# A change to a kernel

A Trainium2 kernel in Tile. Each change is traced through the code before it is run; then its result is given, and at the end why.

## The inputs

From the reference program:

~~~python
D_MODEL = 1024
BATCH = 1
SEQ = 1024
DEPTH = 1
DEC_BATCH = 1
DEC_SEQ = 4096
PAST_LEN = 128
ATTN_WIDTH = D_MODEL // 2
HYENA_WIDTH = D_MODEL - ATTN_WIDTH
HEAD_DIM = 64
N_HEADS = ATTN_WIDTH // HEAD_DIM
DILATED_PATTERNS = ((128, 1), (512, 4), (2048, 16))
HYENA_ORDER = 2
SHORT_CONV_WIDTH = 3
FILTER_EMB_DIM = 33
FILTER_HIDDEN = 64
FILTER_FAST_DECAY_PCT = 0.3
FILTER_SLOW_DECAY_PCT = 1.5
FILTER_DECAY_TARGET = 1e-2
PROJ_WIDTH = 4 * ATTN_WIDTH + (HYENA_ORDER + 2) * HYENA_WIDTH
LN_EPS = 1e-5
RMS_EPS = 1e-6
NEG_INF = -1e30
kernel_name = 'hymba_hyena_dilated_alibi_deepnorm_encoder'
_first_inputs = setup_inputs
_narrow_inputs = setup_inputs
~~~

The reference program's inputs, by name, type and shape:

~~~text
x_prompt: float32 [1, 1024, 1024]
x_sample: float32 [1, 4096, 1024]
w_in: float32 [1, 1024, 4096]
conv_w: float32 [1, 3, 1536]
conv_b: float32 [1, 1536]
filt_w1: float32 [1, 33, 64]
filt_b1: float32 [1, 64]
filt_w2: float32 [1, 64, 64]
filt_b2: float32 [1, 64]
filt_w3: float32 [1, 64, 64]
filt_b3: float32 [1, 64]
filt_freq: float32 [1, 3, 64]
filt_w4: float32 [1, 64, 2048]
hyena_d: float32 [1, 2, 512]
attn_norm_g: float32 [1, 512]
hyena_norm_g: float32 [1, 512]
w_out: float32 [1, 1024, 1024]
ln_g: float32 [1, 1024]
ln_b: float32 [1, 1024]
~~~

## The kernel

This version passes the check below. Parts that the changes do not touch are left out, as marked.

~~~python
import math
from contextlib import ExitStack
import numpy as np
import concourse.bass as bass
import concourse.tile as tile
from concourse import mybir
F32 = mybir.dt.float32
F32R = mybir.dt.float32r
BF16 = mybir.dt.bfloat16
F16 = mybir.dt.float16
AF = mybir.ActivationFunctionType
ALU = mybir.AluOpType
AX = mybir.AxisListType
PSUM = bass.MemoryType.PSUM
DRAM = bass.MemoryType.DRAM
P = 128
D = 1024
C = 512
H = 8
HD = 64
NK = D // P
N1 = 64
# ... lines 23 to 29 stand in the diff
    b = x.view(np.uint32).astype(np.uint64)
    b = (b + 0x7FF + ((b >> 12) & 1)) & 0xFFFFF000
    return b.astype(np.uint32).view(np.float32)
def _hi_lo(x):
    x = np.asarray(x, np.float64)
# ... lines 35 to 55 left out
def _consts():
# ... lines 57 to 59 left out
    for nm, L in SEQS:
        NB = L // N1
        N = 2 * L
# ... lines 63 to 66 left out
        tb = L - tf
# ... lines 68 to 76 left out
        k1 = np.arange(N1)
        idx = ((2 * k1[None, None, :] + 1) * (NB * m1[:, None, None] + n2[None, :, None])) % (2 * N)
        ph = idx * (math.pi / N)
# ... lines 80 to 84 left out
        ph = idx * (math.pi / N)
# ... lines 86 to 90 left out
        k2 = np.arange(NB)
        th = 2 * math.pi * ((n2[:, None] * k2[None, :]) % NB) / NB
# ... lines 93 to 121 left out
    for pi, dil in enumerate(DILS):
        nr = 16 // dil
        j = np.arange(256)
        r, a = j // (256 // nr), j % (256 // nr)
        rel = np.abs((a * nr + r)[None, :] - 64 - q[:, None])
        for h in range(H):
            tab[h, pi] = np.where(rel <= HALF, rel * dil * 2.0 ** -(h + 1), MASKED)
    rel = np.abs((q % 64)[None, :] - (q // 2)[:, None])
    same = (q // 64)[None, :] == (q % 2)[:, None]
    for h in range(H):
        tabp[h] = np.where(same & (rel <= HALF), rel * 16 * 2.0 ** -(h + 1), MASKED)
    lay = lambda t: np.ascontiguousarray(t.reshape(H // 2, 2, 3, P, 256).transpose(0, 3, 1, 2, 4))
    cst["tab_s"] = lay(tab)
# ... lines 135 to 156 stand in the diff
        for i, (l, r) in enumerate(pairs):
            nc.tensor.matmul(out=out, lhsT=l, rhs=r, start=(i == 0), stop=(i == n - 1))
    def rnd(self, out, in_, eng="act", scale=1.0):
        if eng == "act":
            self.nc.scalar.activation(out, in_, AF.Copy, scale=scale)
        elif eng == "dve":
            self.nc.vector.tensor_scalar(out=out, in0=in_, scalar1=scale, scalar2=0.0, op0=ALU.mult, op1=ALU.add)
        else:
            self.nc.gpsimd.tensor_scalar(out=out, in0=in_, scalar1=scale, scalar2=0.0, op0=ALU.mult, op1=ALU.add)
    def rest(self, out, in_, hi, eng="dve"):
        e = self.nc.vector if eng == "dve" else self.nc.gpsimd
        e.tensor_tensor(out=out, in0=in_, in1=hi.bitcast(F32), op=ALU.subtract)
    def scratch(self, ctx):
        dp = self.pool(ctx, "dram", 1, DRAM)
        self.S = {}
        for nm, L in SEQS:
            NB = L // N1
            self.S[nm] = dict(
                L=L, NB=NB, A=L // 16,
                x=self.I["x_" + nm],
# ... lines 177 to 183 stand in the diff
                B=[dp.tile([2 * NB, N1, C], F32, name=f"B{i}_" + nm) for i in range(2)],
                z=[dp.tile([L, C], F32, name=f"z{i}_" + nm) for i in range(2)],
            )
    def globals_(self, ctx):
        nc = self.nc
        gp = self.pool(ctx, "glob")
        self.ident = gp.tile([P, P], F32, name="ident")
        nc.sync.dma_start(out=self.ident, in_=self.I["ident"])
        self.sgn = gp.tile([P, 1], F32, name="sgn")
        nc.sync.dma_start(out=self.sgn, in_=self.I["sgn"])
    def filters(self, ctx):
        nc = self.nc
        cp = self.pool(ctx, "f_c")
        wp = self.pool(ctx, "f_w", 2)
        pp = self.pool(ctx, "f_ps", 1, PSUM)
# ... lines 199 to 201 left out
        for w, nm, n in ((w1, "filt_w1", 33), (w2, "filt_w2", 64), (w3, "filt_w3", 64)):
# ... lines 203 to 213 left out
        for o in range(2):
            st = wp.tile([P, C], F32, name="h")
            for s in range(2):
                c0 = (2 * o + s) * C
# ... lines 218 to 227 left out
        def mlp(nm, c8, fh, fl):
            cur = wp.tile([P, 512], F32, name="mc", bufs=1)
            nc.sync.dma_start(out=cur[0:66], in_=self.I["zf_" + nm][:, c8 * 512:c8 * 512 + 512])
            for i, w in enumerate((w1, w2, w3)):
                ps = pp.tile([P, 512], F32, name="tap")
# ... lines 233 to 246 left out
                cur = wp.tile([P, 512], F32, name="mc", bufs=1)
# ... lines 248 to 255 left out
        for _ in mlp(*chunks[0], *fb[0]):
# ... lines 257 to 268 left out
        for ci, (nm, c8) in enumerate(chunks):
            S = self.S[nm]
            fh, fl = fb[ci % 2]
            nxt = mlp(*chunks[ci + 1], *fb[(ci + 1) % 2]) if ci + 1 < len(chunks) else iter(())
            for j in range(8):
# ... lines 274 to 281 left out
                for o in range(2):
                    ps = pp.tile([P, C], F32, name="tap")
# ... lines 284 to 286 left out
                    if n2 == 0:
                        dsk = wp.tile([P, C], F32, name="go%d" % o)[0:1]
                        nc.sync.dma_start(out=dsk, in_=self.I["hyena_d"][0, o:o + 1])
                        nc.vector.tensor_tensor(out=h[0:1], in0=h[0:1], in1=dsk, op=ALU.add)
                    hh = wp.tile([P, C], F32R, name="hhi")
                    hl = wp.tile([P, C], F32R, name="hlo")
                    self.rnd(hh, h)
                    self.rest(hl, h, hh, "pool" if o else "dve")
                    if prev is not None:
                        finish(prev)
                    prev = (S, o, n2, j % 2, hh, hl, d1h, d1l)
                    yield 1.3
                if j % 2 == 1:
                    next(nxt, None)
            for _ in nxt:
                pass
# ... lines 303 to 319 stand in the diff
            t = xp.tile([P, D], F32, name="xn", bufs=bufs)
            fn(t)
            xs.append(t)
        return xs
    def xT_steps(self, xtp, pp, xs, out, bufs):
# ... lines 325 to 327 left out
        for k0 in range(0, NK, m):
            ps = pp.tile([P, m, n], F32, name="xt")
            for i in range(m):
                for j, t in enumerate(xs):
                    nc.tensor.transpose(out=ps[:, i, j * P:(j + 1) * P], in_=t[:, (k0 + i) * P:(k0 + i + 1) * P],
                                        identity=self.ident)
# ... lines 334 to 340 left out
    def blocks(self, xp, xtp, px, all_loads, bx, bt):
        n = len(all_loads)
        xs = self.xT_load(xp, all_loads[0], bx)
        cur = []
        for _ in self.xT_steps(xtp, px, xs, cur, bt):
            pass
        xs = self.xT_load(xp, all_loads[1], bx) if n > 1 else None
        for g in range(n):
            nxt = []
# ... lines 350 to 354 left out
            cur = nxt
    def proj(self, out, pairs, steps=None):
        nc = self.nc
        for k, ops in enumerate(pairs):
            for i, (l, r) in enumerate(ops):
                nc.tensor.matmul(out=out, lhsT=l, rhs=r, start=(k == 0 and i == 0),
                                 stop=(k == len(pairs) - 1 and i == len(ops) - 1))
            if steps is not None and (k + 1) % (len(pairs) // self.nsteps) == 0:
                next(steps, None)
    def proj_hyena(self, ctx):
        nc = self.nc
        NCT = 12
        wp = self.pool(ctx, "a_w")
        stp = self.pool(ctx, "a_st", 1)
        xp = self.pool(ctx, "a_x")
        xtp = self.pool(ctx, "a_xt")
        tp = self.pool(ctx, "a_t", 2)
# ... lines 372 to 378 stand in the diff
            nc.sync.dma_start(out=cw[:, j], in_=self.I["conv_w"][0, j].rearrange("(k p) -> p k", p=P))
        nc.sync.dma_start(out=cb, in_=self.I["conv_b"][0].rearrange("(k p) -> p k", p=P))
        for nm, L in SEQS:
            S = self.S[nm]
            tail = tp.tile([P, NCT, 2], F32, name="tail")
            nc.vector.memset(tail, 0.0)
            BT = 256
            NBLK = L // BT
            loads = [[(lambda t, r=g * BT + j * P: nc.sync.dma_start(out=t, in_=S["x"][0, r:r + P])) for j in range(BT // P)]
                     for g in range(NBLK)]
            self.nsteps = 4
            for g, xx, steps in self.blocks(xp, xtp, px, loads, 3, 6):
# ... lines 391 to 397 stand in the diff
                    nc.gpsimd.tensor_scalar(out=W[:, 0:2], in0=tail[:, ct], scalar1=1.0, scalar2=0.0,
                                            op0=ALU.mult, op1=ALU.add)
                    nc.scalar.activation(W[:, 2:BT + 2], ps, AF.Copy)
                    nc.gpsimd.tensor_scalar(out=ntail[:, ct], in0=W[:, BT:BT + 2], scalar1=1.0, scalar2=0.0,
                                            op0=ALU.mult, op1=ALU.add)
                    acc = tp.tile([P, BT], F32, name="acc", bufs=3)
                    nc.gpsimd.tensor_scalar(out=acc, in0=W[:, 1:BT + 1], scalar1=cw[:, 1, ct:ct + 1],
                                            scalar2=cb[:, ct:ct + 1], op0=ALU.mult, op1=ALU.add)
                    nc.vector.scalar_tensor_tensor(out=acc, in0=W[:, 0:BT], scalar=cw[:, 0, ct:ct + 1], in1=acc,
                                                   op0=ALU.mult, op1=ALU.add)
                    nc.vector.scalar_tensor_tensor(out=acc, in0=W[:, 2:BT + 2], scalar=cw[:, 2, ct:ct + 1], in1=acc,
                                                   op0=ALU.mult, op1=ALU.add)
                    if ct % 2 == 0:
# ... lines 411 to 417 left out
                    us = tp.tile([P, 2, 2 * P], F32, name="us", bufs=2)
# ... lines 419 to 424 left out
                    cs = slice((ct - 1) * P, (ct + 1) * P)
                    if g == 0:
                        nc.sync.dma_start(out=S["u"][0:P - 1, cs], in_=us[1:P, 0])
                        j0 = 1
                    nc.sync.dma_start(out=S["u"][r0 + j0 * P:r0 + BT, cs].rearrange("(j p) c -> p j c", p=P),
                                      in_=us[:, j0:2])
                    yield 2.8
                tail = ntail
            la = tp.tile([P, NCT], F32, name="la")
            lb = tp.tile([P, NCT], F32, name="lb")
            nc.vector.tensor_tensor(out=la, in0=tail[:, :, 0], in1=cw[:, 0], op=ALU.mult)
            nc.vector.tensor_tensor(out=lb, in0=tail[:, :, 1], in1=cw[:, 1], op=ALU.mult)
# ... lines 437 to 442 stand in the diff
        stp = self.pool(ctx, "b_st", 1)
        xp = self.pool(ctx, "b_x")
        xtp = self.pool(ctx, "b_xt")
# ... lines 446 to 457 stand in the diff
                for s in range(P // n_a):
                    r, a0 = divmod(p0 + s * n_a, A)
                    out.append((slice(s * n_a, (s + 1) * n_a), r, slice(a0, a0 + n_a)))
                return out
            def ld(t, p0):
                for sl, r, a in pieces(p0):
                    nc.sync.dma_start(out=t[sl], in_=xr[r, a])
            BT = 256
            loads = [[(lambda t, p0=g * BT + j * P: ld(t, p0)) for j in range(BT // P)] for g in range(L // BT)]
            self.nsteps = 4
# ... lines 468 to 475 stand in the diff
                    nc.scalar.activation(qs, ps, AF.Copy)
                    dst = S["qT"] if c2 < 2 else S["kT"]
                    c0 = (c2 % 2) * 2 * P
                    nc.sync.dma_start(out=dst[c0:c0 + 2 * P, g * BT:(g + 1) * BT].rearrange("(i p) t -> p i t", p=P), in_=qs)
                    yield 5.3
# ... lines 481 to 498 stand in the diff
        tp = self.pool(ctx, "c_t", 2)
        pp = self.pool(ctx, "c_ps", 1, PSUM)
# ... lines 501 to 512 stand in the diff
            gate = S["u"][:, (n + 1) * C:(n + 2) * C]
            dst = S["z"][n]
            zr = src.rearrange("(m n) c -> m n c", n=NB)
            gr = gate.rearrange("(m n) c -> m n c", n=NB)
            dr = dst.rearrange("(m n) c -> m n c", n=NB)
            for k in M:
                nc.gpsimd.dma_start(out=M[k], in_=self.I[k + "_" + nm])
            for n2 in range(0, NB, 2):
                if n2 % 4 == 0:
                    dz = []
                    for k in ("h", "l"):
                        t = tp.tile([P, 4, P], F32R, name="cs" + k)
                        nc.gpsimd.dma_start(out=t, in_=self.I[f"dz{k}_{nm}"][:, n2:n2 + 4])
# ... lines 526 to 532 left out
                for j in range(2):
                    ps = pp.tile([P, C], F32, name="c1")
# ... lines 535 to 541 left out
            for s in range(NB):
# ... lines 543 to 574 left out
                pi = pp.tile([P, C], F32, name="c1")
# ... lines 576 to 585 left out
            for n2 in range(0, NB, 2):
# ... lines 587 to 589 left out
                        t = tp.tile([P, 8, 64], F32R, name="cs" + k)
# ... lines 591 to 595 left out
                for j in range(2):
                    b = tp.tile([P, C], F32, name="x", bufs=2)
# ... lines 598 to 600 left out
                    self.rnd(bh, b)
                    self.rest(bl, b, bh, "pool" if j else "dve")
                    ps = pp.tile([P, C], F32, name="c1")
                    jj = n2 % 8 + j
                    self.mm3(ps[0:64], [(i2[0][:, jj], bh), (i2[0][:, jj], bl), (i2[1][:, jj], bh)])
                    nc.vector.tensor_tensor(out=zo[:, j], in0=ps[0:64], in1=gt[:, j], op=ALU.mult)
                    yield 0.65
# ... lines 608 to 614 stand in the diff
            cur = []
            for r in range(ed):
# ... lines 617 to 625 stand in the diff
    def attention(self, ctx):
        nc = self.nc
        cp = self.pool(ctx, "t_c")
        sp = self.pool(ctx, "t_s", 2)
        pp = self.pool(ctx, "t_ps", 1, PSUM)
        CH = 1024
        Lm = max(L for _, L in SEQS)
        qs = [cp.tile([P, Lm], F32R, name=f"qs{i}") for i in range(2)]
        k1 = [cp.tile([P, Lm], F32R, name=f"k1{i}") for i in range(2)]
        k2 = cp.tile([P, Lm], F32R, name="k2")
        def load(nm, hp, c):
            S = self.S[nm]
            A = S["A"]
            b0 = 0 if S["L"] == Lm else hp * CH
            for i in range(2):
                h = 2 * hp + i
                top = slice(64 * i, 64 * i + 64)
                bot = slice(64 - 64 * i, 128 - 64 * i)
                cs = slice(b0 + c * CH, b0 + (c + 1) * CH)
                src = slice(c * CH, (c + 1) * CH)
                kst = sp.tile([P, CH], F32, name="kst", bufs=2)
                nc.sync.dma_start(out=kst[top], in_=S["kT"][h * HD:(h + 1) * HD, src])
                qst = sp.tile([P, CH], F32, name="qst", bufs=2)
                nc.sync.dma_start(out=qst[top], in_=S["qT"][h * HD:(h + 1) * HD, src])
                self.rnd(k1[i][top, cs], kst[top])
                self.rnd(k1[i][bot, cs], kst[top], "pool")
                self.rest(k2[top, cs], kst[top], k1[i][top, cs], "pool")
                qv = lambda t, p: t[p, b0:b0 + S["L"]].rearrange("p (a r) -> p r a", r=16)[:, c * CH // A:(c + 1) * CH // A]
                q3 = qst[top].rearrange("p (r a) -> p r a", a=A)
                self.rnd(qv(qs[i], top), q3, scale=-0.125)
                nc.vector.scalar_tensor_tensor(out=qv(qs[i], bot), in0=q3, scalar=-0.125,
                                               in1=qv(qs[i], top).bitcast(F32),
                                               op0=ALU.mult, op1=ALU.subtract)
        loads = []
        for nm, L in SEQS:
            for hp in range(H // 2):
                for c in range(L // CH):
                    loads.append((nm, hp, c))
        loads.reverse()
# ... lines 665 to 770 stand in the diff
            b = hist[-1 - LB] if len(hist) > LB else None
            c = hist[-1 - LC] if len(hist) > LC else None
            stage_a(st)
            if b:
                stage_b(b)
            stage_a2(st)
            stage_a3(st)
            if b:
# ... lines 779 to 791 stand in the diff
                stage_b2(hist[-k])
        for k in range(LC, 0, -1):
            stage_c(hist[-k])
    def output(self, ctx):
        nc = self.nc
        wp = self.pool(ctx, "o_w")
        stp = self.pool(ctx, "o_st", 2)
        tp = self.pool(ctx, "o_t", 2)
        pp = self.pool(ctx, "o_ps", 2, PSUM)
        ng = wp.tile([P, NK], F32, name="ng")
        nc.sync.dma_start(out=ng[:, 0:4], in_=self.I["attn_norm_g"][0].rearrange("(k p) -> p k", p=P))
        nc.sync.dma_start(out=ng[:, 4:8], in_=self.I["hyena_norm_g"][0].rearrange("(k p) -> p k", p=P))
        lng = wp.tile([P, D], F32, name="lng")
        lnb = wp.tile([P, D], F32, name="lnb")
        nc.sync.dma_start(out=lng, in_=self.I["ln_g"][0:1].to_broadcast([P, D]))
# ... lines 807 to 814 stand in the diff
        for nm, L in SEQS:
            S = self.S[nm]
            for g in range(L // P):
                rows = slice(g * P, (g + 1) * P)
                xt = tp.tile([P, D], F32, name="x")
                nc.sync.dma_start(out=xt, in_=S["x"][0, rows])
                oo = tp.tile([P, 3, H, 66], F32, name="oo")
                nc.sync.dma_start(out=oo, in_=S["o"][:, rows].rearrange("b p h e -> p b h e"))
                zz = tp.tile([P, C], F32, name="zz")
                nc.sync.dma_start(out=zz, in_=S["z"][1][rows])
                xh = tp.tile([P, NK, P], F32R, name="xh", bufs=1)
                xl = tp.tile([P, NK, P], F32R, name="xl", bufs=1)
                for k4 in range(2):
                    ps = pp.tile([P, 4, P], F32, name="tr")
                    for k in range(4):
                        kk = k4 * 4 + k
                        nc.tensor.transpose(out=ps[:, k], in_=xt[:, kk * P:(kk + 1) * P], identity=self.ident)
                    self.rnd(xh[:, k4 * 4:k4 * 4 + 4], ps)
                    self.rest(xl[:, k4 * 4:k4 * 4 + 4], ps, xh[:, k4 * 4:k4 * 4 + 4])
                si = tp.tile([P, 2, C], F32, name="si", bufs=1)
                for i in range(2):
                    wh, wl = wgh[i]
                    ps = pp.tile([P, C], F32, name="g")
# ... lines 838 to 851 stand in the diff
                for b in range(3):
                    nc.vector.tensor_tensor(out=ww[:, b], in0=ww[:, b], in1=den, op=ALU.mult)
                ac = [tp.tile([P, H, HD], F32, name=f"ac{b}", bufs=1) for b in range(3)]
                for b in range(3):
                    nc.gpsimd.tensor_tensor(out=ac[b], in0=oo[:, b, :, 0:64],
                                            in1=ww[:, b].rearrange("p (h o) -> p h o", o=1).to_broadcast([P, H, HD]),
                                            op=ALU.mult)
                nc.vector.tensor_tensor(out=ac[0], in0=ac[0], in1=ac[1], op=ALU.add)
                nc.vector.tensor_tensor(out=ac[0], in0=ac[0], in1=ac[2], op=ALU.add)
                av = ac[0].rearrange("p h d -> p (h d)")
                st = tp.tile([P, 2], F32, name="st")
                nc.scalar.activation(ac[1].rearrange("p h d -> p (h d)"), av, AF.Square, accum_out=st[:, 0:1])
                nc.scalar.activation(ac[2].rearrange("p h d -> p (h d)"), zz, AF.Square, accum_out=st[:, 1:2])
# ... lines 865 to 870 left out
                mh = tp.tile([P, NK, P], F32R, name="mh", bufs=1)
                ml = tp.tile([P, NK, P], F32R, name="ml", bufs=1)
                for k4 in range(2):
                    ps = pp.tile([P, 4, P], F32, name="tr")
                    for k in range(4):
                        kk = k4 * 4 + k
                        nc.tensor.transpose(out=ps[:, k], in_=mf[:, kk * P:(kk + 1) * P], identity=self.ident)
                    self.rnd(mh[:, k4 * 4:k4 * 4 + 4], ps)
                    self.rest(ml[:, k4 * 4:k4 * 4 + 4], ps, mh[:, k4 * 4:k4 * 4 + 4])
                hh = tp.tile([P, D], F32, name="hh")
                bst = tp.tile([P, 2, 6], F32, name="bst")
# ... lines 882 to 888 stand in the diff
                mv = tp.tile([P, 2], F32, name="mv")
                nc.vector.bn_aggr(out=mv, in_=bst)
                rs = tp.tile([P, 2], F32, name="rs")
                nc.scalar.activation(rs[:, 0:1], mv[:, 1:2], AF.Sqrt, bias=eps[:, 1:2])
                nc.vector.reciprocal(rs[:, 0:1], rs[:, 0:1])
                nc.vector.scalar_tensor_tensor(out=rs[:, 1:2], in0=mv[:, 0:1], scalar=-1.0, in1=rs[:, 0:1],
                                               op0=ALU.mult, op1=ALU.mult)
                nc.scalar.activation(hh, hh, AF.Identity, scale=rs[:, 0:1], bias=rs[:, 1:2])
                nc.gpsimd.tensor_tensor(out=hh, in0=hh, in1=lng, op=ALU.mult)
# ... lines 898 to 915 stand in the diff
def kernel(**inputs):
    import concourse.bacc as _bacc
    from concourse.bass_utils import run_bass_kernel_spmd as _run
    nc = _bacc.Bacc("TRN2", target_bir_lowering=False, num_devices=1)
    arrays = {_ALIAS.get(k, k): np.ascontiguousarray(inputs[k]) for k in _INS}
    arrays.update(_consts())
    I = {k: nc.dram_tensor(k, v.shape, mybir.dt.from_np(v.dtype), kind="ExternalInput").ap() for k, v in arrays.items()}
    O = {"y_" + nm: nc.dram_tensor("y_" + nm, (1, L, D), F32, kind="ExternalOutput").ap() for nm, L in SEQS}
    with tile.TileContext(nc, schedule_with_timeline_sim=True) as tc:
        _Kernel(tc, I, O).build()
    r = _run(nc, [arrays], core_ids=[0])
    return r.results[0]["y_p"], r.results[0]["y_s"]
~~~

## The check

Each version is built for the chip and then run in the instruction-level simulator with its race detector on. The run must end, and the outputs must be finite and agree with the reference within bounds. A version can fail by a data race, a semaphore race, a deadlock, NaN or inf, wrong values, a read of memory that it has not written, or a refusal by the build. The simulator fills memory that was never written with NaN and refuses most reads of bytes that still belong to an earlier tile. Tile gives a tile its slot at its first write; tiles of one tag take their slots in the order in which the code first writes them, while other ready work may be reordered; a deadlock over slots is found when the kernel is built. The race detector takes semaphore waits and drains, with what follows from them, as order. Queue order serves between TensorE's matmuls and transposes, except in the row-tile case below; on another engine it does not order a compute instruction's write after an earlier compute instruction's read, whatever the distance. It also counts as data races, when nothing orders them, two engines on one PSUM bank and 32-partition quadrant, reads included; two matmuls from different row tiles of one tiling mode into one bank and quadrant; and two Pool instructions in which different Q7 cores both read or both write the same 16 partitions, the cores being counted from each operand's start partition. A wait on an engine's compute instruction covers its earlier compute instructions. Most reads of SBUF or PSUM bytes last written under another tensor's name are refused, padding included.

## Change 1, to the kernel above

~~~diff
--- before.py
+++ after.py
@@ -23,7 +23,11 @@
 DILS = (1, 4, 16)
 HALF = 64
 MASKED = 1.0e30
+VC = (0, HD + 2, 2 * HD + 2)
+VW = 3 * HD + 2
 ALPHA = 2.0 ** 0.25
+FF, CF = 2.4, 3.0
+PG, VG = 3, 6
 SEQS = (("s", 4096), ("p", 1024))
 def _r12(x):
     x = np.asarray(x, np.float32)
@@ -135,22 +139,31 @@
     tab[:, 2, :, 0:P] = tabp
     cst["tab_p"] = lay(tab)
     return cst
-def _interleave(*gens):
-    live = [[0.0, w, g] for g, w in gens]
+def _interleave(done, *gens):
+    live = [[0.0, None, g] for g in gens]
     while live:
-        live.sort(key=lambda e: e[0] / e[1])
-        e = live[0]
+        ready = [e for e in live if e[1] is None or e[1] in done]
+        e = min(ready, key=lambda e: e[0])
+        if e[1] is not None:
+            e[0] = max([e[0]] + [r[0] for r in ready])
+            e[1] = None
         try:
-            e[0] += next(e[2])
+            v = next(e[2])
         except StopIteration:
-            live.pop(0)
+            live.remove(e)
+            continue
+        if isinstance(v, str):
+            e[1] = v
+        else:
+            e[0] += v
 class _Kernel:
     def __init__(self, tc, I, O):
         self.tc, self.nc, self.I, self.O = tc, tc.nc, I, O
     def pool(self, ctx, name, bufs=1, space=None):
-        if space is None:
-            return ctx.enter_context(self.tc.tile_pool(name=name, bufs=bufs))
-        return ctx.enter_context(self.tc.tile_pool(name=name, bufs=bufs, space=space))
+        kw = {} if space is None else {"space": space}
+        if space is not DRAM:
+            kw.update(side="right" if name[0] in "fc" else "left", reuse_waits="tile")
+        return ctx.enter_context(self.tc.tile_pool(name=name, bufs=bufs, **kw))
     def mm3(self, out, pairs):
         nc = self.nc
         n = len(pairs)
@@ -177,7 +190,7 @@
                 u=dp.tile([L, 3 * C], F32, name="u_" + nm),
                 qT=dp.tile([C, L], F32, name="qT_" + nm),
                 kT=dp.tile([C, L], F32, name="kT_" + nm),
-                v=dp.tile([L, H, 3, HD], BF16, name="v_" + nm),
+                v=dp.tile([L, H, VW], BF16, name="v_" + nm),
                 o=dp.tile([3, L, H, 66], F32, name="o_" + nm),
                 G=[dp.tile([2 * N1, NB, C], F32, name=f"G{i}_" + nm) for i in range(2)],
                 X=[dp.tile([2 * N1, NB, C], F32, name=f"X{i}_" + nm) for i in range(2)],
@@ -303,17 +316,19 @@
         finish(prev)
     def load_w(self, wp, stp, src, ncol, name, scale=None):
         nc = self.nc
-        wh = wp.tile([P, NK, ncol], F32R, name=name + "h")
-        wl = wp.tile([P, NK, ncol], F32R, name=name + "l")
-        for k in range(NK):
-            for c0 in range(0, ncol, 512):
+        parts = []
+        for c0 in range(0, ncol, 512):
+            wh = wp.tile([P, NK, 512], F32R, name=f"{name}h{c0}")
+            wl = wp.tile([P, NK, 512], F32R, name=f"{name}l{c0}")
+            for k in range(NK):
                 st = stp.tile([P, 512], F32, name="wst")
                 nc.sync.dma_start(out=st, in_=src[k * P:(k + 1) * P, c0:c0 + 512])
                 if scale is not None:
                     nc.vector.tensor_scalar_mul(st, st, scale[:, k:k + 1])
-                self.rnd(wh[:, k, c0:c0 + 512], st)
-                self.rest(wl[:, k, c0:c0 + 512], st, wh[:, k, c0:c0 + 512], "pool" if (c0 // 512 + k) % 2 else "dve")
-        return wh, wl
+                self.rnd(wh[:, k], st)
+                self.rest(wl[:, k], st, wh[:, k], "pool" if k % 2 else "dve")
+            parts.append((wh, wl))
+        return parts
     def xT_load(self, xp, loads, bufs):
         xs = []
         for fn in loads:
@@ -372,7 +387,7 @@
         px = self.pool(ctx, "a_px", 2, PSUM)
         pm = self.pool(ctx, "a_pm", 2, PSUM)
         pt = self.pool(ctx, "a_pt", 1, PSUM)
-        wh, wl = self.load_w(wp, stp, self.I["w_in"][0][:, 4 * C:7 * C], 3 * C, "wu")
+        wu = self.load_w(wp, stp, self.I["w_in"][0][:, 4 * C:7 * C], 3 * C, "wu")
         cw = wp.tile([P, 3, NCT], F32, name="cw")
         cb = wp.tile([P, NCT], F32, name="cb")
         for j in range(3):
@@ -391,7 +406,8 @@
                 ntail = tp.tile([P, NCT, 2], F32, name="tail")
                 for ct in range(NCT):
                     ps = pm.tile([P, BT], F32, name="u")
-                    cs = slice(ct * P, ct * P + P)
+                    wh, wl = wu[ct // 4]
+                    cs = slice(ct % 4 * P, ct % 4 * P + P)
                     self.proj(ps, [((wh[:, k, cs], xx[k][0]), (wh[:, k, cs], xx[k][1]), (wl[:, k, cs], xx[k][0]))
                                    for k in range(NK)], steps if ct == NCT - 1 else None)
                     W = tp.tile([P, BT + 2], F32, name="W", bufs=3)
@@ -437,6 +453,7 @@
             nc.vector.tensor_tensor(out=lb, in0=lb, in1=cb, op=ALU.add)
             nc.vector.tensor_tensor(out=la, in0=la, in1=lb, op=ALU.add)
             nc.sync.dma_start(out=S["u"][L - 1].rearrange("(k p) -> p k", p=P), in_=la)
+            self.done.add("u_" + nm)
     def proj_qkv(self, ctx):
         nc = self.nc
         wp = self.pool(ctx, "b_w")
@@ -446,12 +463,12 @@
         tp = self.pool(ctx, "b_t", 2)
         px = self.pool(ctx, "b_px", 2, PSUM)
         pm = self.pool(ctx, "b_pm", 3, PSUM)
-        wh, wl = self.load_w(wp, stp, self.I["w_in"][0][:, 0:3 * C], 3 * C, "wq")
+        wq = self.load_w(wp, stp, self.I["w_in"][0][:, 0:3 * C], 3 * C, "wq")
         for nm, L in SEQS:
             S = self.S[nm]
             A = S["A"]
             xr = S["x"][0].rearrange("(a r) d -> r a d", r=16)
-            vr = S["v"].rearrange("(a r) h b c -> r a (h b c)", r=16)
+            vr = S["v"].rearrange("(a r) h c -> r a (h c)", r=16)
             n_a = min(A, P)
             def pieces(p0):
                 out = []
@@ -468,8 +485,9 @@
             for g, xx, steps in self.blocks(xp, xtp, px, loads, 3, 6):
                 for c2 in range(4):
                     ps = pm.tile([P, 2, BT], F32, name="qk")
+                    wh, wl = wq[c2 // 2]
                     for i in range(2):
-                        cs = slice((2 * c2 + i) * P, (2 * c2 + i + 1) * P)
+                        cs = slice((2 * c2 + i) % 4 * P, ((2 * c2 + i) % 4 + 1) * P)
                         self.proj(ps[:, i], [((wh[:, k, cs], xx[k][0]), (wh[:, k, cs], xx[k][1]), (wl[:, k, cs], xx[k][0]))
                                              for k in range(NK)])
                     qs = tp.tile([P, 2, BT], F32, name="qs", bufs=2)
@@ -481,18 +499,20 @@
                 for j in range(BT // P):
                     ps = pm.tile([P, 512], F32, name="qk")
                     js = slice(j * P, j * P + P)
-                    ws = slice(2 * C, 3 * C)
-                    self.proj(ps, [((xx[k][0][:, js], wh[:, k, ws]), (xx[k][0][:, js], wl[:, k, ws]), (xx[k][1][:, js], wh[:, k, ws]))
+                    wh, wl = wq[2]
+                    self.proj(ps, [((xx[k][0][:, js], wh[:, k]), (xx[k][0][:, js], wl[:, k]), (xx[k][1][:, js], wh[:, k]))
                                    for k in range(NK)], steps if j == BT // P - 1 else None)
-                    vt = tp.tile([P, H, 3, HD], BF16, name="vt", bufs=2)
+                    vt = tp.tile([P, H, VW], BF16, name="vt", bufs=2)
+                    nc.gpsimd.memset(vt[:, :, HD:HD + 2], 1.0)
+                    v0, v1, v2 = (vt[:, :, c:c + HD] for c in VC)
                     r1 = tp.tile([P, H, HD], F32, name="qs", bufs=2)
                     pv = ps.rearrange("p (h d) -> p h d", h=H)
-                    nc.scalar.activation(vt[:, :, 0], pv, AF.Copy)
-                    nc.vector.tensor_tensor(out=r1, in0=pv, in1=vt[:, :, 0], op=ALU.subtract)
-                    nc.gpsimd.tensor_scalar(out=vt[:, :, 1], in0=r1, scalar1=1.0, scalar2=0.0, op0=ALU.mult, op1=ALU.add)
-                    nc.gpsimd.tensor_tensor(out=vt[:, :, 2], in0=r1, in1=vt[:, :, 1], op=ALU.subtract)
+                    nc.scalar.activation(v0, pv, AF.Copy)
+                    nc.vector.tensor_tensor(out=r1, in0=pv, in1=v0, op=ALU.subtract)
+                    nc.gpsimd.tensor_scalar(out=v1, in0=r1, scalar1=1.0, scalar2=0.0, op0=ALU.mult, op1=ALU.add)
+                    nc.gpsimd.tensor_tensor(out=v2, in0=r1, in1=v1, op=ALU.subtract)
                     for sl, r, a in pieces(g * BT + j * P):
-                        nc.sync.dma_start(out=vr[r, a], in_=vt[sl].rearrange("p h b c -> p (h b c)"))
+                        nc.sync.dma_start(out=vr[r, a], in_=vt[sl].rearrange("p h c -> p (h c)"))
                     yield 5.3
     def convs(self, ctx):
         cp = self.pool(ctx, "c_c")
@@ -501,12 +521,15 @@
         M = {k: cp.tile([P, P], F32R, name=k) for k in ("mh", "ml", "mih", "mil")}
         for n in range(2):
             yield from self.conv(n, M, tp, pp)
+        self.done.add("z")
     def conv(self, n, M, tp, pp):
         nc = self.nc
         swap = [(i + 16) % 32 for i in range(32)]
         dre = [i % 16 for i in range(32)]
         dim = [16 + i % 16 for i in range(32)]
         for nm, L in SEQS:
+            if n == 0:
+                yield "u_" + nm
             S = self.S[nm]
             NB = S["NB"]
             src = S["u"][:, 0:C] if n == 0 else S["z"][0]
@@ -608,7 +631,7 @@
                 nc.sync.dma_start(out=dr[:, n2:n2 + 2], in_=zo)
     def units(self, nm):
         L = self.S[nm]["L"]
-        groups = []
+        pats = []
         for pi, dil in enumerate(DILS):
             ed = min(dil, L // P)
             S = L // ed
@@ -617,9 +640,8 @@
                 for q0 in range(0, S, P):
                     k0, k1 = max(0, q0 - HALF), min(S, q0 + P + HALF)
                     cur.append((pi, ed, r, q0, k0, k1 - k0))
-            for i in range(0, len(cur), 8):
-                groups.append(cur[i:i + 8])
-        return groups
+            pats.append(cur)
+        return pats
     def key_tiles(self, r, k0, W):
         n = W if W <= P else W // 2
         return [(r, k0 + i * n, n) for i in range(W // n)]
@@ -665,106 +687,124 @@
         for _ in range(Lm // CH):
             load(*loads.pop())
         def stage_a(st):
-            L, A, ed, r, q0, k0, W, i, nr = (st[k] for k in ("L", "A", "ed", "r", "q0", "k0", "W", "i", "nr"))
-            b0 = st["b0"]
-            top = slice(64 * i, 64 * i + 64)
+            L, A, ed, r, q0, k0, W, nr, b0 = (st[k] for k in ("L", "A", "ed", "r", "q0", "k0", "W", "nr", "b0"))
             ka0, kna = k0 // nr, W // nr
             f = lambda t: t[:, b0:b0 + L].rearrange("p (m d a) -> p d m a", d=ed, a=A)[:, r, :, ka0:ka0 + kna]
-            qa = qs[i][:, b0:b0 + L].rearrange("p (j d) -> p d j", d=ed)[:, r, q0:q0 + P]
-            sc = pp.tile([P, W], F32, name="sc", bufs=2)
-            nc.tensor.matmul(out=sc, lhsT=qa, rhs=f(k1[i]), start=True, stop=False)
-            nc.tensor.matmul(out=sc, lhsT=qa[top], rhs=f(k2)[top], start=False, stop=True)
+            sc = pp.tile([P, 2, 256], F32, name="sc", bufs=2)
+            for i in range(2):
+                top = slice(64 * i, 64 * i + 64)
+                qa = qs[i][:, b0:b0 + L].rearrange("p (j d) -> p d j", d=ed)[:, r, q0:q0 + P]
+                nc.tensor.matmul(out=sc[:, i, 0:W], lhsT=qa, rhs=f(k1[i]), start=True, stop=False)
+                nc.tensor.matmul(out=sc[:, i, 0:W], lhsT=qa[top], rhs=f(k2)[top], start=False, stop=True)
             st["sc"] = sc
         def stage_a2(st):
-            L, A, ed, r, q0, k0, W, i, nr = (st[k] for k in ("L", "A", "ed", "r", "q0", "k0", "W", "i", "nr"))
+            k0, q0, W, nr, ui = (st[k] for k in ("k0", "q0", "W", "nr", "ui"))
             sc, kna = st["sc"], W // nr
-            sb = sp.tile([P, W], F32, name="sb", bufs=3)
-            nm_ = st["ob"][:, st["ui"], i, 64:65]
+            sb = sp.tile([P, 2, 256], F32, name="sb", bufs=2)
             off = 0 if W == P else (k0 - q0 + HALF) // nr
             na = P // nr if W == P else 256 // nr
-            tv = st["tb"][:, i, st["pi"], 0:nr * na].rearrange("p (m a) -> p m a", m=nr)[:, :, off:off + kna]
-            nc.vector.tensor_tensor_reduce(
-                out=sb.rearrange("p (a m) -> p m a", m=nr),
-                in0=sc.rearrange("p (m a) -> p m a", m=nr), in1=tv, scale=1.0,
-                scalar=3.0e38, op0=ALU.add, op1=ALU.min, accum_out=nm_)
-            st["sb"], st["nm"] = sb, nm_
+            for i in range(2):
+                tv = st["tb"][:, i, 0:nr * na].rearrange("p (m a) -> p m a", m=nr)[:, :, off:off + kna]
+                nc.vector.tensor_tensor_reduce(
+                    out=sb[:, i, 0:W].rearrange("p (a m) -> p m a", m=nr),
+                    in0=sc[:, i, 0:W].rearrange("p (m a) -> p m a", m=nr), in1=tv, scale=1.0,
+                    scalar=3.0e38, op0=ALU.add, op1=ALU.min, accum_out=st["ob"][:, ui, i, 65:66])
+            st["sb"] = sb
         def stage_a3(st):
-            W, sb, nm_, i = st["W"], st["sb"], st["nm"], st["i"]
-            pr = sp.tile([P, W], F32, name="pr", bufs=4)
-            nc.scalar.activation(pr, sb, AF.Exp, bias=nm_, scale=-1.0, accum_out=st["ob"][:, st["ui"], i, 65:66])
+            W, sb, ui = st["W"], st["sb"], st["ui"]
+            pr = sp.tile([P, 2, 256], F32, name="pr", bufs=3)
+            for i in range(2):
+                nc.scalar.activation(pr[:, i, 0:W], sb[:, i, 0:W], AF.Exp, bias=st["ob"][:, ui, i, 65:66], scale=-1.0)
             st["pr"] = pr
         def stage_b(st):
             kts = st["kts"]
             n, nkt = kts[0][2], len(kts)
-            pt = pp.tile([P, 2, P], F32, name="pt", bufs=2)
-            for t in range(nkt):
-                nc.tensor.transpose(out=pt[0:n, t], in_=st["pr"][:, t * n:(t + 1) * n], identity=self.ident)
-            th = sp.tile([P, 2, P], F16, name="th", bufs=4)
-            tl = sp.tile([P, 2, P], F16, name="tl", bufs=4)
-            nc.scalar.activation(th[0:n, 0:nkt], pt[0:n, 0:nkt], AF.Copy)
+            pt = pp.tile([P, 2, 2, P], F32, name="pt", bufs=2)
+            for i in range(2):
+                for t in range(nkt):
+                    nc.tensor.transpose(out=pt[0:n, i, t], in_=st["pr"][:, i, t * n:(t + 1) * n], identity=self.ident)
+            th = sp.tile([P, 2, 2, P], F16, name="th", bufs=3)
+            tl = sp.tile([P, 2, 2, P], F16, name="tl", bufs=3)
+            nc.scalar.activation(th[0:n, :, 0:nkt], pt[0:n, :, 0:nkt], AF.Copy)
             st["th"], st["tl"], st["pt"] = th, tl, pt
         def stage_b2(st):
             n, nkt = st["kts"][0][2], len(st["kts"])
             th, tl, pt = st["th"], st["tl"], st["pt"]
-            nc.vector.tensor_tensor(out=tl[0:n, 0:nkt], in0=pt[0:n, 0:nkt], in1=th[0:n, 0:nkt], op=ALU.subtract)
+            nc.vector.tensor_tensor(out=tl[0:n, :, 0:nkt], in0=pt[0:n, :, 0:nkt], in1=th[0:n, :, 0:nkt], op=ALU.subtract)
         pvs = {}
         def stage_c(st):
-            kts, i, ui = st["kts"], st["i"], st["ui"]
+            kts, ui = st["kts"], st["ui"]
             n, nkt = kts[0][2], len(kts)
-            if ui == 0 and i == 0:
-                pvs[0] = pp.tile([P, 4, 2, HD], F32, name="pv", bufs=2)
-            pv = pvs[0][:, ui, i]
-            ops = []
-            for t in range(nkt):
-                vv = st["V"][0:n, st["vt"][kts[t]], i]
-                ops += [(st["th"][0:n, t], vv[:, b * HD:(b + 1) * HD]) for b in range(3)]
-                ops += [(st["tl"][0:n, t], vv[:, b * HD:(b + 1) * HD]) for b in range(2)]
-            self.mm3(pv, ops)
-            if ui == 3 and i == 1:
+            if ui == 0:
+                pvs[0] = pp.tile([P, PG, 2, 66], F32, name="pv", bufs=1)
+            for i in range(2):
+                pv = pvs[0][:, ui, i]
+                for t in range(nkt):
+                    vv = st["V"][0:n, st["vt"][kts[t]], i]
+                    ops = [("th", 0, 65), ("tl", 0, 65), ("th", 1, 64), ("tl", 1, 64), ("th", 2, 64)]
+                    for j, (p, b, w) in enumerate(ops):
+                        nc.tensor.matmul(out=pv[:, 0:w], lhsT=st[p][0:n, i, t], rhs=vv[:, VC[b]:VC[b] + w],
+                                         start=(t == 0 and j == 0), stop=(t == nkt - 1 and j == 4))
+            sub = st["sub"]
+            if ui == len(sub) - 1:
                 ob, S, ed, hp = st["ob"], st["S"], st["ed"], st["hp"]
-                nc.scalar.activation(ob[:, :, :, 0:HD], pvs[0], AF.Copy)
+                nc.scalar.activation(ob[:, 0:ui + 1, :, 0:65], pvs[0][:, 0:ui + 1, :, 0:65], AF.Copy)
                 es = slice(2 * hp * 66, (2 * hp + 2) * 66)
                 osrc = S["o"][st["pi"]].rearrange("(j d) h e -> d j (h e)", d=ed)
-                for u, (_, _, r, q0, _, _) in enumerate(st["four"]):
+                for u, (_, _, r, q0, _, _) in enumerate(sub):
                     nc.sync.dma_start(out=osrc[r, q0:q0 + P, es], in_=ob[:, u].rearrange("p h e -> p (h e)"))
+        def load_v(S, hp, ed, grp):
+            V = sp.tile([P, 2 * VG, 2, VW], BF16, name="V", bufs=2)
+            vsrc = S["v"].rearrange("(j d) h c -> d j (h c)", d=ed)
+            hs = slice(2 * hp * VW, (2 * hp + 2) * VW)
+            vt, vk = {}, []
+            for (_, _, r, q0, k0, W) in grp:
+                for kk in self.key_tiles(r, k0, W):
+                    if kk not in vt:
+                        vt[kk] = len(vk)
+                        vk.append(kk)
+            i = 0
+            while i < len(vk):
+                r, kk0, n = vk[i]
+                m = 1
+                while i + m < len(vk) and vk[i + m] == (r, kk0 + m * n, n):
+                    m += 1
+                nc.sync.dma_start(out=V[0:n, i:i + m].rearrange("p t h c -> p t (h c)"),
+                                  in_=vsrc[r, kk0:kk0 + m * n, hs].rearrange("(t p) c -> p t c", p=n))
+                i += m
+            return V, vt
         def unit_stream():
+            work = []
             for nm, L in SEQS:
+                pats = self.units(nm)
+                for hp in range(H // 2):
+                    for pi, us in enumerate(pats):
+                        for g in range(0, len(us), VG):
+                            work.append((nm, L, hp, pi, us[g:g + VG], g == 0, g + VG >= len(us)))
+            def prep(w):
+                nm, L, hp, pi, grp, first, _ = w
+                if first:
+                    tb = sp.tile([P, 2, 256], F32, name="tb", bufs=2)
+                    nc.sync.dma_start(out=tb, in_=self.I["tab_" + nm][hp, :, :, pi])
+                    cur["tb"] = tb
+                return load_v(self.S[nm], hp, grp[0][1], grp) + (cur["tb"],)
+            cur = {}
+            nxt = prep(work[0])
+            for wi, w in enumerate(work):
+                nm, L, hp, pi, grp, _, lastg = w
+                V, vt, tb = nxt
+                if wi + 1 < len(work):
+                    nxt = prep(work[wi + 1])
                 S = self.S[nm]
-                A = S["A"]
-                groups = self.units(nm)
-                for hp in range(H // 2):
-                    tb = sp.tile([P, 2, 3, 256], F32, name="tb", bufs=2)
-                    nc.sync.dma_start(out=tb, in_=self.I["tab_" + nm][hp])
-                    b0 = 0 if L == Lm else hp * CH
-                    for grp in groups:
-                        pi, ed = grp[0][:2]
-                        V = sp.tile([P, 16, 2, 192], BF16, name="V", bufs=2)
-                        vsrc = S["v"].rearrange("(j d) h b c -> d j (h b c)", d=ed)
-                        hs = slice(2 * hp * 192, (2 * hp + 2) * 192)
-                        vt, vk = {}, []
-                        for (_, _, r, q0, k0, W) in grp:
-                            for kk in self.key_tiles(r, k0, W):
-                                if kk not in vt:
-                                    vt[kk] = len(vk)
-                                    vk.append(kk)
-                        i = 0
-                        while i < len(vk):
-                            r, kk0, n = vk[i]
-                            m = 1
-                            while i + m < len(vk) and vk[i + m] == (r, kk0 + m * n, n):
-                                m += 1
-                            nc.sync.dma_start(out=V[0:n, i:i + m].rearrange("p t h c -> p t (h c)"),
-                                              in_=vsrc[r, kk0:kk0 + m * n, hs].rearrange("(t p) c -> p t c", p=n))
-                            i += m
-                        for half in range(0, 8, 4):
-                            four = grp[half:half + 4]
-                            ob = sp.tile([P, 4, 2, 66], F32, name="ob", bufs=2)
-                            for ui, (_, _, r, q0, k0, W) in enumerate(four):
-                                for i in range(2):
-                                    yield dict(S=S, L=L, A=A, ed=ed, nr=16 // ed, pi=pi, r=r, q0=q0, k0=k0, W=W, i=i, ui=ui,
-                                               hp=hp, ob=ob, tb=tb, V=V, vt=vt, kts=self.key_tiles(r, k0, W), four=four,
-                                               b0=b0, grp_last=(grp is groups[-1]), last=(ui == 3 and i == 1 and half == 4 and pi == 2))
-        LB, LC = 2, 4
+                for s0 in range(0, len(grp), PG):
+                    sub = grp[s0:s0 + PG]
+                    ob = sp.tile([P, PG, 2, 66], F32, name="ob", bufs=3)
+                    for ui, (_, ed, r, q0, k0, W) in enumerate(sub):
+                        yield dict(S=S, L=L, A=S["A"], ed=ed, nr=16 // ed, pi=pi, r=r, q0=q0, k0=k0, W=W, ui=ui, hp=hp,
+                                   ob=ob, tb=tb, V=V, vt=vt, kts=self.key_tiles(r, k0, W), sub=sub,
+                                   b0=0 if L == Lm else hp * CH,
+                                   end=(pi == 2 and lastg and s0 + PG >= len(grp) and ui == len(sub) - 1))
+        LB, LC = 1, 2
         hist = []
         for st in unit_stream():
             hist.append(st)
@@ -779,13 +819,15 @@
                 stage_b2(b)
             if c:
                 stage_c(c)
-            if st["last"] and loads:
+            del hist[:-1 - LC]
+            if loads and st["pi"] == 2 and st["L"] == Lm:
                 if self.S[loads[-1][0]]["L"] == Lm:
-                    load(*loads.pop())
-                elif st["S"]["L"] == Lm and st["grp_last"]:
+                    if st["r"] % 4 == 3 and st["q0"] + P >= Lm // 16:
+                        load(*loads.pop())
+                elif st["end"]:
                     while loads:
                         load(*loads.pop())
-            yield 0.7
+            yield 1.4
         for k in range(LC, 0, -1):
             if k <= LB:
                 stage_b(hist[-k])
@@ -807,8 +849,8 @@
         nc.sync.dma_start(out=lnb, in_=self.I["ln_b"][0:1].to_broadcast([P, D]))
         wgh = []
         for i, c0 in enumerate((3 * C, 7 * C)):
-            wgh.append(self.load_w(wp, stp, self.I["w_in"][0][:, c0:c0 + C], C, f"wg{i}"))
-        woh, wol = self.load_w(wp, stp, self.I["w_out"][0], D, "wo", scale=ng)
+            wgh += self.load_w(wp, stp, self.I["w_in"][0][:, c0:c0 + C], C, f"wg{i}")
+        wo = self.load_w(wp, stp, self.I["w_out"][0], D, "wo", scale=ng)
         eps = wp.tile([P, 2], F32, name="eps")
         nc.vector.memset(eps[:, 0:1], 1e-6)
         nc.vector.memset(eps[:, 1:2], 1e-5)
@@ -838,14 +880,14 @@
                     self.mm3(ps, [(x[:, k], w[:, k]) for k in range(NK) for w, x in ((wh, xh), (wl, xh), (wh, xl))])
                     nc.scalar.activation(si[:, i], ps, AF.Silu)
                 mm = tp.tile([P, H], F32, name="mm")
-                nc.vector.tensor_tensor(out=mm, in0=oo[:, 0, :, 64], in1=oo[:, 1, :, 64], op=ALU.min)
-                nc.vector.tensor_tensor(out=mm, in0=mm, in1=oo[:, 2, :, 64], op=ALU.min)
+                nc.vector.tensor_tensor(out=mm, in0=oo[:, 0, :, 65], in1=oo[:, 1, :, 65], op=ALU.min)
+                nc.vector.tensor_tensor(out=mm, in0=mm, in1=oo[:, 2, :, 65], op=ALU.min)
                 ww = tp.tile([P, 3, H], F32, name="ww")
                 for b in range(3):
-                    nc.vector.tensor_tensor(out=ww[:, b], in0=mm, in1=oo[:, b, :, 64], op=ALU.subtract)
+                    nc.vector.tensor_tensor(out=ww[:, b], in0=mm, in1=oo[:, b, :, 65], op=ALU.subtract)
                 nc.scalar.activation(ww, ww, AF.Exp)
                 wl3 = tp.tile([P, 3, H], F32, name="wl3")
-                nc.vector.tensor_tensor(out=wl3, in0=ww, in1=oo[:, :, :, 65], op=ALU.mult)
+                nc.vector.tensor_tensor(out=wl3, in0=ww, in1=oo[:, :, :, 64], op=ALU.mult)
                 den = tp.tile([P, H], F32, name="den")
                 nc.vector.tensor_reduce(out=den, in_=wl3.rearrange("p b h -> p h b"), axis=AX.X, op=ALU.add)
                 nc.vector.reciprocal(den, den)
@@ -882,7 +924,8 @@
                 for i in range(2):
                     ps = pp.tile([P, C], F32, name="y")
                     cs = slice(i * C, (i + 1) * C)
-                    self.mm3(ps, [(x[:, k], w[:, k, cs]) for k in range(NK) for w, x in ((woh, mh), (wol, mh), (woh, ml))])
+                    woh, wol = wo[i]
+                    self.mm3(ps, [(x[:, k], w[:, k]) for k in range(NK) for w, x in ((woh, mh), (wol, mh), (woh, ml))])
                     nc.vector.scalar_tensor_tensor(out=hh[:, cs], in0=xt[:, cs], scalar=ALPHA, in1=ps,
                                                    op0=ALU.mult, op1=ALU.add)
                     nc.vector.bn_stats(out=bst[:, i], in_=hh[:, cs])
@@ -898,18 +941,21 @@
                 nc.gpsimd.tensor_tensor(out=hh, in0=hh, in1=lnb, op=ALU.add)
                 nc.sync.dma_start(out=self.O["y_" + nm][0, rows], in_=hh)
                 yield 22.0
+    def chain(self, *phases):
+        for name, f in phases:
+            with ExitStack() as ph:
+                for v in getattr(self, name)(ph):
+                    yield v if isinstance(v, str) else v * f
     def build(self):
+        self.done = set()
         with ExitStack() as ctx:
             self.scratch(ctx)
             self.globals_(ctx)
-            for phase in (
-                (("proj_hyena", (), 700.0), ("filters", (), 235.0)),
-                (("proj_qkv", (), 640.0), ("convs", (), 496.0)),
-                (("attention", (), 610.0),),
-                (("output", (), 880.0),),
-            ):
-                with ExitStack() as ph:
-                    _interleave(*[(getattr(self, m)(ph, *a), w) for m, a, w in phase])
+            _interleave(self.done,
+                        self.chain(("proj_hyena", 1.0), ("proj_qkv", 1.0), ("attention", 1.0), ("wait_z", 1.0), ("output", 1.0)),
+                        self.chain(("filters", FF), ("convs", CF)))
+    def wait_z(self, ctx):
+        yield "z"
 _INS = ["x_prompt", "x_sample", "w_in", "conv_w", "conv_b", "filt_w1", "filt_b1", "filt_w2", "filt_b2", "filt_w3",
         "filt_b3", "filt_freq", "filt_w4", "hyena_d", "attn_norm_g", "hyena_norm_g", "w_out", "ln_g", "ln_b"]
 _ALIAS = {"x_prompt": "x_p", "x_sample": "x_s"}
~~~

### Trace

1. The hunks in order.
- Constants: `VC=(0,66,130)`, `VW=194`, `PG=3`, `VG=6`, rates `FF`, `CF`.
- `_interleave` gains waits on names in `done`. `pool` gains `side` and `reuse_waits`.
- DRAM `v` becomes `[L,H,194]`.
- `load_w` makes one hi/lo pair per 512 columns; its callers index the parts.
- `proj_hyena` and `convs` add names to `done`; `conv` yields a name.
- `vt` gets two columns of ones.
- `units` returns one list per pattern.
- Attention treats two heads at once: `sc`, `sb`, `pr`, `pt`, `th`, `tl` gain a head dim, `pv` becomes `[P,3,2,66]` with one slot, `ob` has three slots, and V and `tb` are fetched one group ahead.
- `output` swaps columns 64 and 65.
- `build` runs two chains.

2. Can both chains wait at once? Chain two stops at "u_s" and "u_p". Chain one supplies both in `self.done.add("u_" + nm)` before it reaches `wait_z`. "z" is added after the last yield of `convs`, so the same `next` closes the convs pools and ends chain two. If chain one is waiting, chain two is ready, so `min(ready)` always has an element.

3. Do u and z exist before they are read? The conv instructions for u are created after the last write of u, since `yield "u_" + nm` precedes them. For n=1 the source is z[0], made earlier by the same chain. `output` reads z[1] after "z". q, k and v come from the preceding phase of chain one.

4. Pool nesting: names starting with f or c go right, all others left. Chain two opens and closes only right pools, chain one only left ones above `glob`, so each side is a stack. The left PSUM banks are 2+2+1 in hyena, 2+3 in qkv, 2+2+1 in attention: five each. `output` has tr, g, y at two slots, six, with convs closed by then. The f_ps and c_ps tag counts are partly left out. The total SBUF sum cannot be formed for the same reason; attention itself is about 140 KiB: 80 for q/k, 16 for kst/qst, 18.2 for V, the rest small.

5. `load_w`: `ct // 4` with `ct % 4 * P` covers twelve tiles over three parts. q/k: c2=0,1 take part 0, c2=2,3 part 1, with column tile (2·c2+i)%4. V takes part 2. `wgh +=` appends one pair per gate, so `wgh[i]` still unpacks. `wo[i]` matches output half i. Every index maps to the old column.

6. vt columns: v0 is 0:64, ones 64:66, v1 66:130, v2 130:194. All 194 are written before the DMA, so nothing unwritten is stored. The Pool writes start at partition 0 with 128 rows, so each Q7 core meets only its own partitions.

7. `load_v`, first group of s, dilation 1: unit q0=0 has W=192, giving two 96-row tiles; q0=128 to 640 have W=256, two 128-row tiles each. Total 12, equal to `2 * VG`. A group of 32 units splits as five sixes and a two; the remainder needs four tiles. For p, dilation 16, ed=8, W=128, one tile per unit. The run merging keeps r and n equal. Reads use `V[0:n, ...]`, exactly the rows loaded.

8. Does the prefetch deadlock? When group w starts, `prep(work[wi+1])` writes V(w+1) into the slot of V(w-1), while stage_c of the last two units of w-1 is still to come in code. Those stages need V(w-1), th, tl and a pv tile; none needs V(w+1). ob: the first sub of w wants the slot of three subs ago, whose output DMAs are already issued in code. No cycle is present, even with SP in code order. `tb` readers are stage_a2, which run at once, so its two slots serve.

9. Scores: `sc` is `[P,2,256]` fp32, 2048 bytes, exactly one bank. For i=0 a 128-row matmul starts, then one with `qa[top]`, rows 0:64. For i=1 a 128-row matmul starts, then rows 64:128. The second start clears the bank's bits, but the i=0 group has finished, and data stays. So values are right.

10. Does this bank hold a row-tile conflict? Previously each head had its own sc tile. Now the 64-row matmuls of rows 0:64 and rows 64:128 target one bank and all quadrants. That is the pair named as a race, if nothing orders them. Between them on the queue is `lhsT=qa, rhs=f(k1[i]), start=True` of i=1, which uses all 128 rows, a different tiling. The first 64-row matmul shares rows with it and precedes it; the last one shares rows with it and follows. The Trainium skill's TensorE page says matmuls start and complete in program order, and its PSUM page reports collisions for different row tiles of one mode. With a full-array matmul between, overlap looks impossible. Whether the detector carries order through that middle matmul is not shown, so this place stays open as a risk.

11. stage_a2: the minimum goes to ob column 65, which stage_a3 reads as bias. `sb[:, i, 0:W]` is written for the width read. `tab[hp, :, :, pi]` is `[P,2,256]`, so `st["tb"][:, i, 0:nr * na]` matches. The accumulator of the exponential is gone; column 64 must now come from elsewhere.

12. stage_b: `pt` is 2·2·128·4 = 2048 bytes, one bank. For nkt=1 only t=0 is written and read. LB=1: unit n-1 is transposed at n, and its `pr` (three slots) is alive. LC=2 with three th/tl slots covers the lag.

13. stage_c: pv is 3·2·66·4 = 1584 bytes, one bank. Per (ui, i) the first product has start; per key tile the first product has width 65, the second also 65, the remaining three 64. Column 64 sums th+tl against ones, over both key tiles: the softmax denominator. Later starts clear only finished groups' bits. The copy takes 0:65 of `0:ui+1`, so unwritten column 65 of pv and absent units are never read. ob has 64 from this copy and 65 from stage_a2, so the 66-wide DMA is complete. `output` reads 65 as minimum and 64 as sum: consistent.

14. Early load of the next heads: during dilation 16, after r=3, q0=128, chunk 0 is loaded. k columns 0:1024 hold r=0..3 (A=256), and q is written for residues 0..3 only. Later units use r≥4, and stage_a for r=3 has been emitted. Middle trip r=7 loads chunk 1; r=15 loads chunk 3. For hp=3 the next load is p, done at `end`. Four loads per head pair match.

15. Tail: after the loop hist keeps three. k=2 runs stage_c of hist[-2], whose stage_b ran in the last trip; k=1 runs stage_b, b2, c. No stage is lost.

16. Weighing: indices, columns, slots and waits close. The riskiest new access is the shared `sc` bank written from two row tiles; the line that separates them is the full-height `start=True` matmul of i=1. A data race there is the chief possible fault, and unformed space sums come next. The forecast is that the version passes, with moderate confidence.

Verdict before the run: it passes the check (chance of passing: 62 in 100).

### Result

The version failed with a data race.

~~~text
PsumBankConflict: PSUM bank conflict (core 0): PE WRITE(sc_25100) and the earlier PE WRITE(sc_25100) both use PSUM bank 0, partitions 0-31, and nothing orders them: the earlier instruction is PE instruction #13862 and engine PE is only synchronized with PE instructions through #13857. PSUM collision: two Tensor Engine matmuls from different row tiles (stationary operands at SBUF partitions 0 and 64, tiling mode 64x128) write the same PSUM bank quadrant (partitions 0-127 and 0-127) without ordering. The PE array runs different row tiles of one tiling mode concurrently; on trn2 this is NRT error 1004 (PSUM_COLLISION) at 4 or more fp32 columns per matmul and silently wrong sums at 1-2 columns.
Prior Instruction I-25102 :  PE Matmult out=[dt.float32@sc_25100_set:[[512, 128], [1, 256]]] in=[dt.float32r@k2_24969_set+12:[[4096, 64], [256, 16], [1, 16]], dt.float32r@qs0_24965_set+256:[[4096, 64], [1, 128]]] start_tensor_calc=False stop_tensor_calc=True tile_size=(64, 128) tile_position=(0, 0) 
Current Instruction I-25104 :  PE Matmult out=[dt.float32@sc_25100_set+256:[[512, 128], [1, 256]]] in=[dt.float32r@k2_24969_set+262156:[[4096, 64], [256, 16], [1, 16]], dt.float32r@qs1_24966_set+262400:[[4096, 64], [1, 128]]] start_tensor_calc=False stop_tensor_calc=True tile_size=(64, 128) tile_position=(64, 0)  update:S[PE_49]+=2
~~~

## Trying a fix

Step 10 found this place and left it open. I-25102 (`qs0`, tile_position (0, 0)) and I-25104 (`qs1`, (64, 0)) share `sc_25100`, bank 0. PE is synchronized only through #13857, before #13862; under this check the full-height matmul does not order the two. Each head needs its own bank.

~~~diff
--- before.py
+++ after.py
@@ -691,11 +691,13 @@
             ka0, kna = k0 // nr, W // nr
             f = lambda t: t[:, b0:b0 + L].rearrange("p (m d a) -> p d m a", d=ed, a=A)[:, r, :, ka0:ka0 + kna]
-            sc = pp.tile([P, 2, 256], F32, name="sc", bufs=2)
+            scs = []
             for i in range(2):
+                sc = pp.tile([P, W], F32, name="sc", bufs=2)
                 top = slice(64 * i, 64 * i + 64)
                 qa = qs[i][:, b0:b0 + L].rearrange("p (j d) -> p d j", d=ed)[:, r, q0:q0 + P]
-                nc.tensor.matmul(out=sc[:, i, 0:W], lhsT=qa, rhs=f(k1[i]), start=True, stop=False)
-                nc.tensor.matmul(out=sc[:, i, 0:W], lhsT=qa[top], rhs=f(k2)[top], start=False, stop=True)
-            st["sc"] = sc
+                nc.tensor.matmul(out=sc, lhsT=qa, rhs=f(k1[i]), start=True, stop=False)
+                nc.tensor.matmul(out=sc, lhsT=qa[top], rhs=f(k2)[top], start=False, stop=True)
+                scs.append(sc)
+            st["sc"] = scs
         def stage_a2(st):
             k0, q0, W, nr, ui = (st[k] for k in ("k0", "q0", "W", "nr", "ui"))
@@ -708,5 +710,5 @@
                 nc.vector.tensor_tensor_reduce(
                     out=sb[:, i, 0:W].rearrange("p (a m) -> p m a", m=nr),
-                    in0=sc[:, i, 0:W].rearrange("p (m a) -> p m a", m=nr), in1=tv, scale=1.0,
+                    in0=sc[i].rearrange("p (m a) -> p m a", m=nr), in1=tv, scale=1.0,
                     scalar=3.0e38, op0=ALU.add, op1=ALU.min, accum_out=st["ob"][:, ui, i, 65:66])
             st["sb"] = sb
~~~

The two `sc` slots become one bank per head, so the two row tiles never meet in one bank and the PSUM total stays at two banks for `sc`. The next unit's score matmuls must wait for `stage_a2` of the present unit; those reads come earlier in code and need no later score, so no slot cycle forms. Faults later in attention or `output` could still have been hidden, which keeps the chance below certain. Chance of passing: 82 in 100.

The patched version passed the check.

The patched version passed, so its values and orders held in the simulator; it was not run on a chip. The patch cures the fault and gives up only two units of scores in flight: the two `sc` slots now serve one unit. "Each head needs its own bank" is too strong, since a wait would also do. "Never meet in one bank" is not shown: a reused slot is protected by the wait for its `stage_a2` read.

## Why change 1 failed

The check's own rule decides the case: queue order serves between TensorE instructions except across row tiles of one tiling mode in one bank and quadrant, and only waits and drains count as order. Before the change the row tiles were the same, but each head had its own `sc` tile, and a bank came back only after the DVE read of its earlier tile, which itself waits for the matmuls.

For a chip this stays unclear (not run). The Trainium skill's PSUM page reports the error for such row tiles; whether the full-height matmul between them keeps this pair apart on a chip is not shown by this run.

The trace in hindsight. Step 10 found the exact pair, but only left it open as a risk. It said "With a full-array matmul between, overlap looks impossible" and called the detector's treatment "not shown". The check's own wording showed it: queue order serves between TensorE's matmuls and transposes, "except in the row-tile case below", and it takes waits and drains as order. The middle matmul brings neither between the heads; the DVE read in `stage_a2` is emitted after all four matmuls, so it cannot separate them. Sharing rows with each neighbour was an argument about the array's hardware, used as if it were a recorded order.

Step 16 repeated the error by naming that matmul as "the line that separates them", and ranked a data race as the chief possible fault yet forecast a pass. Step 9's value argument rests on queue order too, so it does not answer the collision.

Step 7's "Total 12" is false: neighbouring units share a key tile, for example (0, 192, 128) for q0=128 and q0=256, and `if kk not in vt:` keeps it once, so the first group has 2 + 6 = 8 key tiles. Twelve is only the bound of two per unit, so V is still large enough. The byte counts of steps 4, 9 and 13 hold, and the patched version passed with the V, `pv` and `ob` slots as they were.

To carry over. When a change merges PSUM tiles into one bank, list each matmul's stationary start partition and height; two different row tiles of one mode in one bank and 32-partition quadrant need a wait or a drain that orders them, or separate banks or quadrants, and under this check a full-height matmul between them does not count.
